# A change to a kernel

A Trainium2 kernel in raw Bass. Each change is traced through the code before it is run; then its result is given, and at the end why.

## The inputs

From the reference program:

~~~python
D_MODEL = 1024
BATCH = 1
SEQ = 1024
DEPTH = 2
N_ATTN_HEADS = 8
HEAD_DIM = 64
ATTN_WIDTH = N_ATTN_HEADS * HEAD_DIM
CONV_CHANNELS = D_MODEL - ATTN_WIDTH
MIX_WIDTH = ATTN_WIDTH + CONV_CHANNELS
IN_PROJ_WIDTH = 3 * ATTN_WIDTH + 2 * CONV_CHANNELS
CONV_WIDTH = 31
DILATED_PATTERNS = ((128, 1), (512, 4), (2048, 16))
MAX_DILATION = 16
BLOCK = 128
ROPE_THETA = 10000.0
D_FF = 2816
FFN_CONV_WIDTH = 3
EPS = 1e-6
NEG_INF = -1e30
POS_OFFSET_MAX = 4096
kernel_name = "hybrid_dilated_attn_conformer_convffn"
_drawn_inputs = setup_inputs
def setup_inputs(seed: int = 0) -> dict:
    key = jax.random.key(seed)
    ks = jax.random.split(key, 18)
    f32 = jnp.float32
    nrm = lambda k, shape, scale: jax.random.normal(k, shape, f32) * scale
    x = jax.random.normal(ks[0], (BATCH, SEQ, D_MODEL), f32)
    offsets = jax.random.randint(ks[1], (BATCH, 1), 0, POS_OFFSET_MAX, dtype=jnp.int32)
    positions = (offsets + jnp.arange(SEQ, dtype=jnp.int32)[None, :]).astype(jnp.int32)
    return {
        "x": x,
        "positions": positions,
        "mix_norm_gain": 1.0 + nrm(ks[2], (DEPTH, D_MODEL), 0.02),
        "w_in": nrm(ks[3], (DEPTH, D_MODEL, IN_PROJ_WIDTH), D_MODEL ** -0.5),
        "q_norm_gain": 1.0 + nrm(ks[4], (DEPTH, HEAD_DIM), 0.02),
        "k_norm_gain": 1.0 + nrm(ks[5], (DEPTH, HEAD_DIM), 0.02),
        "conv_dw_kernel": nrm(ks[6], (DEPTH, CONV_WIDTH, CONV_CHANNELS), CONV_WIDTH ** -0.5),
        "conv_dw_bias": nrm(ks[7], (DEPTH, CONV_CHANNELS), 0.02),
        "conv_ln_gain": 1.0 + nrm(ks[8], (DEPTH, CONV_CHANNELS), 0.02),
        "conv_ln_bias": nrm(ks[9], (DEPTH, CONV_CHANNELS), 0.02),
        "w_out": nrm(ks[10], (DEPTH, MIX_WIDTH, D_MODEL), MIX_WIDTH ** -0.5),
        "ffn_norm_gain": 1.0 + nrm(ks[11], (DEPTH, D_MODEL), 0.02),
        "w_up": nrm(ks[12], (DEPTH, D_MODEL, 2 * D_FF), D_MODEL ** -0.5),
        "ffn_dw_kernel": nrm(ks[13], (DEPTH, FFN_CONV_WIDTH, 2 * D_FF), FFN_CONV_WIDTH ** -0.5),
        "ffn_dw_bias": nrm(ks[14], (DEPTH, 2 * D_FF), 0.02),
        "w_down": nrm(ks[15], (DEPTH, D_FF, D_MODEL), D_FF ** -0.5),
    }
def setup_inputs(seed=0):
    import zlib
    import numpy as np
    out = dict(_drawn_inputs(seed))
    spreads = {}
    factors = {'mix_norm_gain': 3.887,
     'q_norm_gain': 8.0,
     'k_norm_gain': 8.0,
     'conv_ln_gain': 4.141,
     'conv_ln_bias': 4.359,
     'ffn_norm_gain': 2.908,
     'ffn_dw_bias': 2.895}
    for name, (base, spread) in spreads.items():
        noise = np.random.default_rng([zlib.crc32(name.encode()), seed]).standard_normal(out[name].shape)
        drawn = base * np.exp(spread * noise) if base else spread * noise
        out[name] = __import__('jax').numpy.asarray(drawn.astype(out[name].dtype))
    for name, factor in factors.items():
        out[name] = (out[name] * factor).astype(out[name].dtype)
    return out
~~~

## The kernel

This version passes the check below. Parts that the changes do not touch are left out, as marked.

~~~python
from contextlib import ExitStack
import numpy as np
import concourse.bass as bass
import concourse.mybir as mybir
F32 = mybir.dt.float32
F32R = mybir.dt.float32r
I32 = mybir.dt.int32
ALU = mybir.AluOpType
ACT = mybir.ActivationFunctionType
AX = mybir.AxisListType
P = 128
D_MODEL = 1024
SEQ = 1024
DEPTH = 2
HEADS = 8
HEAD_DIM = 64
ATTN = HEADS * HEAD_DIM
CONV_CH = D_MODEL - ATTN
TAPS = 31
PATTERNS = ((128, 1), (512, 4), (2048, 16))
ROPE_THETA = 10000.0
D_FF = 2816
FFN_TAPS = 3
EPS = 1e-6
NEG = -1e30
SCALE = HEAD_DIM ** -0.5
KT = D_MODEL // P
TB = SEQ // P
BANK = 512
CT = CONV_CH // P
PAIRS = HEADS // 2
HALF = HEAD_DIM // 2
HPT = P // HALF
QKG = 2 * HEADS // HPT
FT = D_FF // P
GROUPS = FT // 2
U_V = 2 * CT + 2 * QKG
U_OUT = U_V + PAIRS
U_FFN = U_OUT + KT
UNITS = U_FFN + 3 * FT
M_PROJ, M_SCORE = 0, U_OUT
M_OUT = M_SCORE + HEADS * TB
M_UP = M_OUT + 2 * KT
MM = M_UP + 2 * FT
STAT_B = 2 + QKG + 2
SMALL = 2 + QKG + 1
B_QK, B_MEAN, B_LN, B_NORM2 = 1, 1 + QKG, 2 + QKG, 3 + QKG
S_QK, S_LN, S_NORM2 = 1, 1 + QKG, 2 + QKG
SQ_ADDS = KT // 2 - 1
QK_STORES = 16 * 4 * HPT * QKG
STEPS = HEADS * TB
O_AT = 22
BLOCKS = (0, 7, 1, 6, 2, 5, 3, 4)
DOWN = GROUPS * KT
X_UPD = 2 * KT + DOWN
C_PAR = TAPS + 3
F_PAR = FFN_TAPS + 1
assert CT == QKG
TAPS_AT = (1, 0, 1, 0, 1, 1, 1, 1)
def tap_schedule():
    slots = {"own": (0,) * 4}
    for i in range(CT - 1):
        tiles = (i, i - 1) if i else (i, i)
        slots[i, "value"], slots[i, "gate"] = (tiles * 2)[:4], (tiles * 4)[:8 if i == 1 else 5]
        slots[i, "norm"] = (tiles * 2)[:4 if i == 2 else 0]
        slots[i, "rope"], slots[i, "read"] = (i + 1, i), (i + 1, i) * 3
    slots["v0"], slots["v1"], slots["v2"] = (CT - 1, CT - 2) * 2, ((CT - 1, CT - 2) * 4)[:7], (0, 1, 0, 1)
    done = [sum(tiles.count(c) for tiles in slots.values()) for c in range(CT)]
    slots["steps"] = sum(((c,) * (TAPS - 1 - done[c]) for c in range(CT)), ())
    order, last = [], {}
    for slot, tiles in slots.items():
        for c in tiles:
            j, ahead = (order[last[c]][2] + 1, last[c]) if c in last else (1, None)
            last[c] = len(order)
            order.append((slot, c, j, ahead))
    return order, last
TAP_ORDER, TAP_LAST = tap_schedule()
N_TAPS = len(TAP_ORDER)
assert N_TAPS == CT * (TAPS - 1)
STEP_TAPS = [n for n in range(N_TAPS) if TAP_ORDER[n][0] == "steps"]
assert HEADS * sum(TAPS_AT) >= len(STEP_TAPS)
QK_COPY = {(2 + 4 * g if g else 0) + half: 2 * g + half for g in range(QKG) for half in range(2)}
def turn_schedule():
    fills = []
    for n in range(STEPS + 9):
        if 2 <= n < STEPS + 2:
            qb = BLOCKS[(n - 2) % TB]
            for a in range(0, qb + 1, 4):
                fills.append((n, "p", n - 2, a, min(a + 4, qb + 1)))
        for half in range(2):
            first = n - O_AT - 2 * half
            if first >= 0 and first % (2 * TB) == 0:
                fills.append((n, "o", first // (2 * TB), half, None))
    return fills
FILLS = turn_schedule()
PT = len(FILLS)
assert PT % 2 == 0
LAST_FILL = [max(i for i, f in enumerate(FILLS) if f[1] == "p" and f[2] == n) for n in range(STEPS)]
def reduction_parts():
    rest, parts = 2 * np.pi, []
    for bits in (8, 8, 12):
        e = np.floor(np.log2(rest)) + 1 - bits
        part = float(np.floor(rest / 2.0 ** e) * 2.0 ** e)
        parts.append(part)
        rest -= part
    return parts + [float(np.float32(rest))]
def trunk(nc, xT, positions, weights, gains, qk_gains, conv_par, ffn_par, inv_freq, mask, outT):
    ctx = ExitStack()
    with ctx:
        def sb(name, shape, dt=F32, to=ctx):
            return to.enter_context(nc.sbuf_tensor(name, shape, dt))
        def sem(name):
            return ctx.enter_context(nc.semaphore(name))
        x = sb("x", [P, KT, SEQ])
        x_hi = sb("x_hi", [P, KT, SEQ], F32R)
        x_lo = sb("x_lo", [P, KT, SEQ], F32R)
# ... lines 117 to 122 left out
        rinv = sb("rinv", [P, SEQ])
# ... lines 124 to 129 left out
        cpar = sb("cpar", [P, DEPTH * CT, C_PAR])
# ... lines 131 to 135 left out
        freq = small[:, 3 * TB + 4:3 * TB + 5]
        eps_ms = sb("eps_ms", [P, TB])
        q_first, k_hh_first, k_ll_first = (sb(n, [P, SEQ], F32R) for n in ("q_first", "k_hh_first", "k_ll_first"))
        v_third = sb("v_third", [P, SEQ])
        mixer = ExitStack()
        y = sb("y", [P, CT, SEQ], to=mixer)
        u_pad = sb("u_pad", [P, CT, TAPS - 1 + SEQ], to=mixer)
        squares1 = [y[:, c, :] for c in range(CT)] + [u_pad[:, c, 0:SEQ] for c in range(CT)]
        proj = ExitStack()
        m2 = sb("m2", [P, SEQ], to=proj); m4 = sb("m4", [P, SEQ], to=proj)
        o1 = sb("o1", [P, SEQ], to=proj); o2 = sb("o2", [P, SEQ], to=proj)
        tg = sb("tg", [P, SEQ], to=proj); ta = sb("ta", [P, SEQ], to=proj)
        sa = sb("sa", [P, SEQ], to=proj); sb_ = sb("sb_", [P, SEQ], to=proj)
        v_raw = (o1, ta, tg, ta)
        y_sum = u_pad[:, 0, 0:SEQ]
        rope_angle, rope_turns = m4[:, 0:SEQ // HPT], m4[:, SEQ // HPT:2 * SEQ // HPT]
        rope_s, rope_c = o1[:, 0:SEQ // HPT], o1[:, SEQ // HPT:2 * SEQ // HPT]
        rope_pos = m2[:, 0:SEQ // HPT]
        proj.close()
        attn = ExitStack()
        q_st = [q_first[:], x_hi[:, PAIRS, :]]
# ... lines 157 to 178 left out
        mm = [ctx.enter_context(nc.psum_tensor(f"mm{i}", [P, 2 * BANK], F32)) for i in range(2)]
        aux = [ctx.enter_context(nc.psum_tensor(f"aux{i}", [P, 2 * BANK], F32)) for i in range(2)]
        stat_b, stat_s = aux
        o_nat = rinv[:].rearrange("p (b c) -> p b c", b=TB)
        rope_scratch = nc.dram_tensor("rope_scratch", (2, HPT, HALF, SEQ // HPT), F32, kind="Internal").ap()
        qk_scratch = nc.dram_tensor("qk_scratch", (2 * HEADS, 2, 2, HALF, SEQ), F32, kind="Internal").ap()
# ... lines 185 to 194 left out
        mm_full = sem("mm_full")
        mm_read = sem("mm_read")
# ... lines 197 to 205 left out
        conv_u = sem("conv_u"); conv_first = sem("conv_first"); tap_done = sem("tap_done")
# ... lines 207 to 226 left out
        N_PARAMS = 4
        quarter = SEQ // HPT
        def at(l, per_layer, base, step=0, i=0):
            return l * per_layer + i * step + base
        def up_unit(g, n):
            return n if g == 0 else 6 * g - 2 + n
        def ffn_slot(f):
            return (f + 2) % 4
        def down_unit(g):
            return 8 + 6 * g if g < GROUPS - 1 else 3 * FT - 2
        def raw_count(l, base, step=0, i=0):
            return (l * (UNITS // 2) + i * (step // 2) + (base // 2 + 1)) * 16
        def plain(eng):
            eng.sem_inc(waits_passed, 1)
        block = ctx.enter_context(nc.Block())
        @block.sync
        def _(sp):
            sp.dma_start(w_raw[0][:], weights[0, 0]).then_inc(raw_loaded[0], 16)
            sp.dma_start(gain[:], gains).then_inc(const_loaded, 16)
# ... lines 246 to 253 left out
            for dst, src in ((qkg, qk_gains), (cpar, conv_par), (fpar, ffn_par), (logcount, mask)):
                sp.dma_start(dst[:], src).then_inc(params_loaded, 16)
            for l in range(DEPTH):
                def load(slot, base, step=0, i=0):
                    sp.wait_ge(weights_split, at(l, UNITS, base + 1, step, i))
                    sp.dma_start(w_raw[slot][:], weights[l, i * step + base]).then_inc(raw_loaded[slot], 16)
                def load_pair(base, step=0, i=0):
                    load(0, base, step, i)
                    load(1, base + 1, step, i)
                def store_qk(g):
                    for part, tiles, done in ((0, (m2, m4), qk_hi), (1, (o1, o2), qk_lo)):
                        for n, o in enumerate(tiles):
                            sp.wait_ge(done, at(l, 2 * QKG, 1 + n, 2, g))
                            for h in range(HPT):
                                sp.dma_start(qk_scratch[g * HPT + h, part, n],
                                             o[h * HALF:(h + 1) * HALF, :]).then_inc(qk_stored, 16)
                def load_head(b, h):
                    def rows(which, *part):
                        src = qk_scratch[(which * HEADS + h,) + part]
                        return src.rearrange("n d s -> (n d) s" if part else "a n d s -> (a n d) s")
                    sp.dma_start(q_st[b].bitcast(F32), rows(0)).then_inc(head_loaded[b], 16)
                    for half in (slice(0, HEAD_DIM), slice(HEAD_DIM, P)):
                        sp.dma_start(k_hh[b][half, :].bitcast(F32), rows(1, 0)).then_inc(head_loaded[b], 16)
                        sp.dma_start(k_ll[b][half, :].bitcast(F32), rows(1, 1)).then_inc(head_loaded[b], 16)
# ... lines 278 to 314 left out
            def split_product(acc, w, operand, start, stop):
                wh, wl = w
                xh, xl = operand
                last = None
                for n, (a, b) in enumerate(((wh, xh), (wh, xl), (wl, xh))):
                    for half in range(2):
                        cols = slice(half * BANK, (half + 1) * BANK)
                        last = pe.matmul(acc[:, cols], a, b[:, cols], start=start and n == 0, stop=stop and n == 2)
                return last
# ... lines 324 to 339 left out
                def sums(sources, rhs, n, s0, step=0, i=0):
                    pe.wait_ge(small_read, at(l, SMALL, s0 + 1, step, i))
                    for b in range(TB):
                        for src in sources:
                            last = pe.matmul(stat_s[:, b * n:(b + 1) * n], src[:, b * P:(b + 1) * P], rhs,
                                             start=src is sources[0], stop=src is sources[-1])
                    last.then_inc(small_full, 1)
                def spread(wide, s0, b0, step=0, i=0):
                    pe.wait_ge(widened, at(l, SMALL, s0 + 1, step, i))
                    pe.wait_ge(statb_read, at(l, STAT_B, b0 + 1, step, i))
                    for b in range(TB):
                        last = pe.transpose(stat_b[:, b * P:(b + 1) * P], wide[:, b * P:(b + 1) * P], ident[:])
                    last.then_inc(statb_full, 1)
                def norm_sums(squares, norm, s0):
                    pe.wait_ge(sq_added2, at(l, 2, norm + 1))
                    sums((squares[KT // 2],), ones[:, 0:1], 1, s0)
# ... lines 356 to 390 left out
                def turn_v(t):
                    pe.wait_ge(mm_read, at(l, MM, U_V + t + 3))
                    if t == 0:
                        pe.wait_ge(small_read, at(l, SMALL, S_LN + 1))
                    else:
                        pe.wait_ge(v_turned, at(l, PAIRS, t))
                    src = v_raw[t]
                    for b in range(TB):
                        last = pe.transpose(stat_s[:, b * P:(b + 1) * P], src[:, b * P:(b + 1) * P], ident[:])
                    last.then_inc(v_turn_full, 1)
# ... lines 401 to 448 left out
                def out_part(u, b, which, k0):
                    pe.wait_ge(weights_split, at(l, UNITS, U_OUT + u + 3))
                    pe.wait_ge(mm_read, at(l, MM, M_OUT + 2 * u + b + 1))
                    for k in which:
                        cols = slice((b * 4 + k) * P, (b * 4 + k + 1) * P)
                        last = split_product(mm[b], (w_hi[u % 2][:, cols], w_lo[u % 2][:, cols]),
                                             (x_hi[:, k0 + k, :], x_lo[:, k0 + k, :]), k == 0, k == 3)
                    if k == 3:
                        last.then_inc(mm_full, 1)
# ... lines 458 to 486 left out
                def ln_sums():
                    pe.wait_ge(ln_added, at(l, CT - 1, CT - 1))
                    pe.wait_ge(o_read, at(l, HEADS, HEADS + 2))
                    sums((tg[:],), ones[:, 0:1], 1, S_LN)
# ... lines 491 to 502 left out
                def up(g, n, j=0, **more):
                    unit(ffn_slot(up_unit(g, n)), n % 2, U_FFN + up_unit(g, n), M_UP + 4 * g + n, 12, 8, j, **more)
                def down(g, j=0):
                    f = down_unit(g)
                    pe.wait_ge(weights_split, at(l, UNITS, U_FFN + f + 4, 12, j))
                    pe.wait_ge(hidden_ready, at(l, FT, 2 * g + 3, 4, j))
                    for m in range(KT):
                        pe.wait_ge(down_read, at(l, DOWN, g * KT + m + 1, 2 * KT, j))
                        cols = slice(m * P, (m + 1) * P)
                        for k in range(2):
                            s = ffn_slot(f + k)
                            last = split_product(aux[m % 2], (w_hi[s][:, cols], w_lo[s][:, cols]),
                                                 (h_hi[g % 2][:, k, :], h_lo[g % 2][:, k, :]), k == 0, k == 1)
                        last.then_inc(down_full, 1)
# ... lines 517 to 550 left out
        def _(act):
# ... lines 552 to 558 left out
            for l in range(DEPTH):
                def hi(slot, base, step=0, i=0):
                    raw = base % 2
                    act.wait_ge(raw_loaded[raw], raw_count(l, base, step, i))
                    act.activation(w_hi[slot][:], w_raw[raw][:], ACT.Copy).then_inc(w_hi_ready, 1)
                def unit_done(mbase, mstep=0, i=0):
                    act.wait_ge(mm_full, at(l, MM, mbase + 1, mstep, i))
                def small_mean(width, s0, count, step=0, i=0, eps=EPS):
                    act.wait_ge(small_full, at(l, SMALL, s0 + 1, step, i))
                    if s0 == 0:
                        act.activation(eps_ms[:], stat_s[:, 0:width], ACT.Copy, bias=EPS * EPS, scale=EPS / count)
                    act.activation(small[:, 0:width], stat_s[:, 0:width], ACT.Copy, bias=eps,
                                   scale=1.0 / count).then_inc(small_read, 1)
                def widen(wide, n, s0, step=0, i=0):
                    act.wait_ge(pow_done, at(l, SMALL, s0 + 1, step, i))
                    act.activation(wide[:].rearrange("p (g w) -> p g w", g=TB * n),
                                   small[:, 0:TB * n].unsqueeze(2).broadcast_to([P, TB * n, P // n]),
                                   ACT.Copy).then_inc(widened, 1)
                def split_x(norm, t, updates):
                    act.wait_ge(x_updated, at(l, X_UPD, updates + t + 1))
                    act.activation(x_hi[:, t, :], x[:, t, :], ACT.Copy, scale=gain[:, l * 2 + norm, t:t + 1]
                                   ).then_inc(x_hi_ready, 1)
                def square(norm, t, squares):
                    if t >= KT - 2:
                        act.wait_ge(sq_added, at(l, 2 * SQ_ADDS, norm * SQ_ADDS + t - KT + 3))
                    act.activation(squares[t], x[:, t, :], ACT.Square).then_inc(x_sq, 1)
                hi(0, 0)
# ... lines 586 to 592 left out
                def read_rinv(b0):
                    act.wait_ge(statb_full, at(l, STAT_B, b0 + 1))
                    act.activation(rinv[:], stat_b[:], ACT.Copy).then_inc(statb_read, 1)
                def conv_gate(c, mbase, i=0):
                    act.wait_ge(mm_read, at(l, MM, mbase + 3, 4, i))
                    act.activation(o2[:], o2[:], ACT.Sigmoid).then_inc(gate_sig, 1)
                def conv_first_tap(c):
                    act.wait_ge(conv_u, at(l, CT, 1, 1, c))
                    act.activation(y[:, c, :], u_pad[:, c, 0:SEQ], ACT.Identity, bias=cpar[:, l * CT + c, TAPS:TAPS + 1],
                                   scale=cpar[:, l * CT + c, 0:1]).then_inc(conv_first, 1)
                def qk_read(half, mbase, i=0):
                    unit_done(mbase + half, 4, i)
                    act.activation((ta, tg)[half][:], mm[half][:], ACT.Copy)
                    act.activation((sa, sb_)[half][:], mm[half][:], ACT.Square).then_inc(qk_copied, 1)
                    hi(half, mbase + half + 2, 4, i)
                def qk_norm(i):
                    small_mean(TB * HPT, S_QK, HEAD_DIM, 1, i, eps=0.0)
                    widen(sb_, HPT, S_QK, 1, i)
                def qk_split(i):
                    for n, (m, o) in enumerate(((m2, o1), (m4, o2))):
                        act.wait_ge(qk_roped, at(l, 2 * QKG, 1 + n, 2, i))
                        act.activation(m[:].bitcast(F32R), o[:], ACT.Copy).then_inc(qk_hi, 1)
                small_mean(TB, 0, D_MODEL)
                qk_read(0, 0)
# ... lines 617 to 619 left out
                if l == 0:
# ... lines 621 to 624 left out
                    for table, src in enumerate((rope_s, rope_c)):
                        act.dma_start(rope_scratch[table].rearrange("c f q -> (c f) q"), src).then_inc(rope_stored, 16)
                act.wait_ge(params_loaded, 16 * N_PARAMS)
                unit_done(2)
# ... lines 629 to 644 left out
                def read_turned_v(t):
                    act.wait_ge(v_turn_full, at(l, PAIRS, t + 1))
                    if t == 3:
                        act.wait_ge(qk_stored, at(l, QK_STORES, QK_STORES + 16))
                    act.activation(v_home[t], stat_s[:], ACT.Copy).then_inc(v_turned, 1)
# ... lines 650 to 661 left out
                def exps(n):
                    h, qb = n // TB, BLOCKS[n % TB]
                    s = sc[n % 3][:, 0:(qb + 1) * P]
                    act.wait_ge(mm_read, at(l, MM, M_SCORE + n + 3))
                    if n % TB == 0:
                        act.wait_ge(o_read, at(l, HEADS, h + 1))
                    act.activation(s, s, ACT.Exp, bias=neg_max[:, n % 4:n % 4 + 1], scale=-1.0,
                                   accum_out=row_sum[:, h % 2, qb:qb + 1]).then_inc(exp_done, 1)
                def read_turn(f):
# ... lines 671 to 673 left out
                    if kind == "p":
# ... lines 675 to 678 left out
                        act.activation(pT[which % 2][:, a:z, :], bank[:, 0:(z - a) * P].rearrange(
                            "p (k q) -> p k q", q=P), ACT.Copy).then_inc(pt_read[f % 2], 1)
                    else:
                        act.activation(x_hi[:, which, a * BANK:(a + 1) * BANK], bank, ACT.Copy).then_inc(o_hi, 1)
                        act.activation(o_nat[:, a * 4:(a + 1) * 4, :], bank.rearrange("p (b c) -> p b c", c=P),
                                       ACT.Copy).then_inc(pt_read[f % 2], 1)
                for n in range(STEPS + 9):
                    for f in range(PT):
# ... lines 687 to 697 left out
                def out_done(u):
                    unit_done(M_OUT + 2 * u + 1)
                    hi(u % 2, U_OUT + u + 2)
                for c in range(CT):
                    act.wait_ge(ln_centered, at(l, CT, c + 1))
                    if c >= 2:
                        act.wait_ge(ln_added, at(l, CT - 1, max(1, c - 2)))
                    act.activation((sa, sb_)[c % 2][:], y[:, c, :], ACT.Square).then_inc(ln_sq, 1)
                out_done(0)
# ... lines 707 to 710 left out
                for c in range(CT):
                    act.wait_ge(ln_scaled, at(l, CT, c + 1))
                    act.activation(y[:, c, :], y[:, c, :], ACT.Silu, bias=cpar[:, l * CT + c, TAPS + 2:TAPS + 3],
                                   scale=cpar[:, l * CT + c, TAPS + 1:TAPS + 2]).then_inc(ln_act, 1)
                out_done(2)
                for c in range(CT):
                    act.wait_ge(ln_act, at(l, CT, c + 1))
                    act.activation(x_hi[:, PAIRS + c, :], y[:, c, :], ACT.Copy).then_inc(ln_hi, 1)
                out_done(3)
                out_done(4)
                out_done(5)
                for t in range(4):
                    split_x(1, t, 2 * KT)
                    square(1, t, squares2)
# ... lines 725 to 739 left out
                read_rinv(B_NORM2)
                def up(g, n, j=0, ahead=4):
                    f, q, t = up_unit(g, n), 4 * g + n, 2 * g + n // 2
                    unit_done(M_UP + q, 8, j)
                    if ahead:
                        hi(ffn_slot(f + ahead), U_FFN + f + ahead, 12, j)
                    u, c = ((ug, cg), (uv, cv))[n % 2]
                    act.wait_ge(mm_read, at(l, MM, M_UP + q + 3, 8, j))
                    if n % 2:
                        act.wait_ge(hidden_ready, at(l, FT, t + 1, 4, j))
# ... lines 750 to 755 left out
                    else:
                        act.wait_ge(hidden_f32, at(l, FT, t + 1, 4, j))
                        act.activation(h_hi[g % 2][:, n // 2, :], cv[:], ACT.Copy).then_inc(hidden_hi, 1)
                for n in range(4):
                    up(0, n, ahead=3 if n < 3 else 0)
# ... lines 761 to 769 left out
        def _(dve):
# ... lines 771 to 784 left out
            def rope_angles():
                dve.wait_ge(positions_loaded, 16 * (HPT + 1))
                ang, turns = rope_angle, rope_turns
                dve.tensor_copy(ang, rope_pos.bitcast(I32))
                dve.drain()
                dve.tensor_scalar(ang, ang, freq, None, ALU.mult)
                dve.drain()
                for dst, shift in ((rope_s, 0.0), (rope_c, 0.25)):
                    dve.tensor_scalar(turns, ang, 1.0 / (2 * np.pi), shift, ALU.mult, ALU.add)
                    dve.drain()
                    dve.tensor_scalar(turns, turns, 12582912.0, None, ALU.add)
                    dve.drain()
                    dve.tensor_scalar(turns, turns, 12582912.0, None, ALU.subtract)
                    dve.drain()
                    src = ang
                    for part in reduction_parts():
                        dve.scalar_tensor_tensor(dst, turns, -part, src, ALU.mult, ALU.add)
                        dve.drain()
                        src = dst
                    if shift:
                        dve.tensor_scalar(dst, dst, float(np.pi / 2), None, ALU.add)
                        dve.drain()
                    dve.tensor_scalar(dst, dst, 3.1415925, -3.1415925, ALU.min, ALU.max)
                    dve.drain()
                dve.sem_inc(rope_reduced, 1)
            dve.wait_ge(const_loaded, 16)
            plain(dve)
            for l in range(DEPTH):
                def lo(slot, base, step=0, i=0):
                    dve.wait_ge(w_hi_ready, at(l, UNITS, base + 1, step, i))
                    dve.tensor_tensor(w_lo[slot][:], w_raw[base % 2][:], w_hi[slot][:].bitcast(F32),
                                      ALU.subtract).then_inc(weights_split, 1)
                def add_to_x(m, buf, full, read, fbase, per, fstep=0, i=0, layer=l):
                    dve.wait_ge(full, at(layer, per, fbase + 1, fstep, i))
                    t = x[:, m, :]
                    dve.tensor_tensor(t, t, buf[:], ALU.add).then_inc(read, 1)
                    dve.drain().then_inc(x_updated, 1)
                def split_x(norm, t):
                    dve.wait_ge(x_hi_ready, at(l, 2 * KT, norm * KT + t + 1))
                    dve.scalar_tensor_tensor(x_lo[:, t, :], x[:, t, :], gain[:, l * 2 + norm, t:t + 1],
                                             x_hi[:, t, :].bitcast(F32), ALU.mult, ALU.subtract).then_inc(x_split, 1)
                def scaled(dst, buf, mbase, mstep=0, i=0):
                    dve.wait_ge(mm_full, at(l, MM, mbase + 1, mstep, i))
                    dve.tensor_tensor(dst, mm[buf][:], rinv[:], ALU.mult).then_inc(mm_read, 1)
                def add_square(t, squares, norm):
                    dve.wait_ge(x_sq, at(l, 2 * KT, norm * KT + t + 1))
                    dve.tensor_tensor(squares[KT // 2], squares[KT // 2], squares[t], ALU.add)
                    dve.drain()
                    if t == KT - 1:
                        dve.wait_ge(sq_added, at(l, 2 * SQ_ADDS, (norm + 1) * SQ_ADDS))
                        dve.tensor_tensor(squares[KT // 2], squares[KT // 2], squares[0], ALU.add).then_inc(sq_added2, 1)
                        dve.drain()
                def first_splits(t):
                    split_x(0, t)
                    if t > KT // 2 + 1:
                        add_square(t - 1, squares1, 0)
                def add_first_square(t):
                    dve.wait_ge(x_sq, t + 1)
                    dve.tensor_tensor(squares1[0], squares1[0], squares1[t], ALU.add).then_inc(sq_added, 1)
                    dve.drain()
                if l == 0:
# ... lines 846 to 858 left out
                            lo(1, 1)
                        else:
                            first_splits(m - 1)
                    first_splits(KT - 1)
                    add_square(KT - 1, squares1, 0)
                def tap(n):
                    slot, c, j, ahead = TAP_ORDER[n]
                    if ahead is None:
                        dve.wait_ge(conv_first, at(l, CT, c + 1))
                    else:
                        dve.wait_ge(tap_done, at(l, N_TAPS, ahead + 1))
                    dve.scalar_tensor_tensor(y[:, c, :], u_pad[:, c, j:j + SEQ], cpar[:, l * CT + c, j:j + 1], y[:, c, :],
                                             ALU.mult, ALU.add).then_inc(tap_done, 1)
                def taps(*slot):
                    for n in range(N_TAPS):
                        if TAP_ORDER[n][0] in (slot, slot[0]):
                            tap(n)
                def conv_value(c, m):
                    scaled(u_pad[:, c, TAPS - 1:], 0, m)
                    lo(0, m + 2)
                def conv_gate(c, m):
                    dve.wait_ge(qk_stored, at(l, QK_STORES, 16 + QK_STORES // QKG * max(c - 1, 0)))
                    scaled(o2[:], 1, m)
                    lo(1, m + 2)
                def conv_gated(c):
                    dve.wait_ge(gate_sig, at(l, CT, c + 1))
                    dve.tensor_tensor(u_pad[:, c, TAPS - 1:], u_pad[:, c, TAPS - 1:], o2[:], ALU.mult
                                      ).then_inc(conv_u, 1)
                def qk_norm(i):
                    dve.wait_ge(statb_full, at(l, STAT_B, 2, 1, i))
                    dve.scalar_tensor_tensor(ta[:], ta[:], qkg[:, l * QKG + i, 0:1], stat_b[:], ALU.mult, ALU.mult)
                    dve.scalar_tensor_tensor(tg[:], tg[:], qkg[:, l * QKG + i, 1:2], stat_b[:], ALU.mult,
                                             ALU.mult).then_inc(statb_read, 1)
                def qk_rope(i, read_v=None):
                    dve.wait_ge(qk_stored, at(l, QK_STORES, 16 + QK_STORES // QKG * i))
                    dve.wait_ge(statb_read, at(l, STAT_B, B_QK + i + 2))
                    dve.tensor_tensor(o1[:], ta[:], cos[:], ALU.mult)
                    dve.tensor_tensor(m2[:], tg[:], sin[:], ALU.mult).then_inc(rope_term, 1)
                    dve.wait_ge(conv_u, at(l, CT, min(i + 2, CT)))
                    dve.tensor_tensor(o2[:], tg[:], cos[:], ALU.mult)
                    dve.tensor_tensor(m4[:], ta[:], sin[:], ALU.mult).then_inc(rope_term, 1)
                    dve.wait_ge(rope_term, at(l, 2 * QKG, 2 * i + 1))
                    dve.tensor_tensor(o1[:], o1[:], m2[:], ALU.subtract).then_inc(qk_roped, 1)
                    dve.wait_ge(rope_term, at(l, 2 * QKG, 2 * i + 2))
                    if read_v:
                        read_v()
                    dve.tensor_tensor(o2[:], o2[:], m4[:], ALU.add).then_inc(qk_roped, 1)
                def qk_split(i):
                    for n, (m, o) in enumerate(((m2, o1), (m4, o2))):
                        dve.wait_ge(qk_hi, at(l, 2 * QKG, 1 + n, 2, i))
                        dve.tensor_tensor(o[:].bitcast(F32R), o[:], m[:], ALU.subtract).then_inc(qk_lo, 1)
                def qk_copies(g):
                    dve.wait_ge(qk_copied, at(l, 2 * QKG, 2 * g + 2))
                    dve.sem_inc(mm_read, 2)
                lo(0, 2)
                lo(1, 3)
                if l == 0:
                    rope_angles()
                qk_copies(0)
                dve.wait_ge(statb_read, at(l, STAT_B, 2))
                dve.memset(u_pad[:, :, 0:TAPS - 1], 0.0)
                dve.wait_ge(params_loaded, 16 * N_PARAMS)
                conv_value(0, 2)
                conv_gate(0, 3)
                conv_gated(0)
                taps("own")
                dve.wait_ge(rope_loaded, 2 * HPT * 16)
                plain(dve)
                for i in range(QKG - 1):
                    taps(i, "value")
# ... lines 929 to 931 left out
                    taps(i, "gate")
                    conv_gate(i + 1, 5 + 4 * i)
                    taps(i, "norm")
# ... lines 935 to 937 left out
                    taps(i, "rope")
                    qk_split(i)
                    lo(0, 8 + 4 * i)
                    taps(i, "read")
                    lo(1, 9 + 4 * i)
                def v_read(t):
                    scaled(v_raw[t][:], t % 2, U_V + t)
                taps("v0")
# ... lines 946 to 949 left out
                taps("v1")
                qk_norm(QKG - 1)
                lo(1, U_V + 3)
                dve.wait_ge(v_turn_full, at(l, PAIRS, 1))
                qk_rope(QKG - 1, read_v=lambda: v_read(1))
                qk_split(QKG - 1)
                v_read(2)
                lo(0, U_V + 4)
                taps("v2")
                dve.wait_ge(v_turn_full, at(l, PAIRS, 2))
                v_read(3)
                def add_mask(n):
                    keys = (BLOCKS[n % TB] + 1) * P
                    dve.wait_ge(mm_full, at(l, MM, M_SCORE + n + 1))
                    if n == 2:
                        dve.wait_ge(qk_stored, at(l, QK_STORES, QK_STORES + 16))
                    if n >= 3:
                        dve.wait_ge(pt_full, at(l, PT, LAST_FILL[n - 3] + 1))
                    plain(dve)
                    dve.tensor_tensor_reduce(sc[n % 3][:, 0:keys], mm[n % 2][:, 0:keys],
                                             logcount[:, SEQ - keys:SEQ], -SCALE, 3e38, ALU.add, ALU.min,
                                             neg_max[:, n % 4:n % 4 + 1]).then_inc(mm_read, 1)
                def read_turn(f):
                    n, kind, which, a, z = FILLS[f]
                    if kind == "p":
                        return
                    fills = [g for g in range(f + 1) if g % 2 == f % 2]
                    dve.wait_ge(pt_read[f % 2], at(l, PT // 2, len(fills) + 1))
                    out = (slice(None), which, slice(a * BANK, (a + 1) * BANK))
                    dve.tensor_tensor(x_lo[out], rinv[:, a * BANK:(a + 1) * BANK], x_hi[out].bitcast(F32),
                                      ALU.subtract)
                    dve.drain().then_inc(o_split, 1)
                def read_out(h):
                    hh = h % 2
                    dve.wait_ge(step_done, at(l, STEPS, (h + 1) * TB))
                    dve.reciprocal(row_rec, row_sum[:, hh, :])
                    dve.drain()
                    dve.tensor_tensor(o_nat[:, :, hh * HEAD_DIM:(hh + 1) * HEAD_DIM],
                                      stat_s[:, hh * BANK:(hh + 1) * BANK].rearrange("p (b c) -> p b c", b=TB),
                                      row_rec.unsqueeze(2).broadcast_to([P, TB, HEAD_DIM]),
                                      ALU.mult).then_inc(o_read, 1)
                step_taps = list(STEP_TAPS)
                for n in range(STEPS + 9):
# ... lines 993 to 1003 left out
                def out_add(u, parts=range(2)):
                    for b in parts:
                        add_to_x(u % 4 * 2 + b, mm[b], mm_full, mm_read, M_OUT + 2 * u + b, MM)
                dve.wait_ge(statb_full, at(l, STAT_B, B_MEAN + 1))
                for c in range(CT):
                    dve.scalar_tensor_tensor(y[:, c, :], stat_b[:], -1.0 / CONV_CH, y[:, c, :], ALU.mult,
                                             ALU.add).then_inc(ln_centered, 1)
                    if c == 1:
                        out_add(0, [0])
# ... lines 1013 to 1019 left out
                for c in range(CT):
                    dve.tensor_tensor(y[:, c, :], y[:, c, :], rinv[:], ALU.mult).then_inc(ln_scaled, 1)
                out_add(2, [1])
                lo(0, U_OUT + 4)
                for c in range(CT):
                    dve.wait_ge(ln_hi, at(l, CT, c + 1))
                    dve.tensor_tensor(x_lo[:, PAIRS + c, :], y[:, c, :], x_hi[:, PAIRS + c, :].bitcast(F32),
                                      ALU.subtract).then_inc(mix_conv, 1)
                for u in range(3, 6):
                    out_add(u)
                    lo(u % 2, U_OUT + 2 + u)
                for t in range(2):
                    split_x(1, t)
# ... lines 1033 to 1049 left out
                dve.wait_ge(statb_read, at(l, STAT_B, B_NORM2 + 2))
                def up(g, n, j=0, ahead=4, between=()):
                    f, q, t = up_unit(g, n), 4 * g + n, 2 * g + n // 2
                    between = list(between)
                    def other_work():
                        if between:
                            between.pop(0)()
# ... lines 1057 to 1080 left out
                def down(g, m, j=0):
                    return lambda: add_to_x(m, aux[m % 2], down_full, down_read, g * KT + m, DOWN, 2 * KT, j)
# ... lines 1083 to 1110 left out
                def rsqrt(width, s0, step=0, i=0):
                    pool.wait_ge(small_read, at(l, SMALL, s0 + 2, step, i))
                    pool.tensor_tensor(small[:, 0:width], small[:, 0:width], neghalf[:].broadcast_to([P, width]),
                                       ALU.pow).then_inc(pow_done, 1)
                def add_squares(squares, norm):
                    for t in range(1, KT // 2):
                        pool.wait_ge(x_sq, at(l, 2 * KT, norm * KT + t + 1))
                        pool.tensor_tensor(squares[0], squares[0], squares[t], ALU.add).then_inc(sq_added, 1)
                        pool.drain()
# ... lines 1120 to 1147 left out
        which, grp = divmod(c, HEADS // HPT)
# ... lines 1149 to 1156 left out
def _tiles(w, cols):
    n = len(cols)
    t = w[:, cols].reshape(KT, P, n, P)
    return t.transpose(2, 1, 0, 3).reshape(n, P, KT * P)
def _per_channel(a, tiles):
    d, n, _ = a.shape
    return np.ascontiguousarray(a.reshape(d, n, tiles, P).transpose(3, 0, 2, 1).reshape(P, d * tiles, n))
def _logcount():
    dist = np.arange(P)[:, None] + SEQ - P - np.arange(SEQ)[None, :]
    count = sum(((dist >= 0) & (dist % d == 0) & (dist <= w)).astype(np.int64) for w, d in PATTERNS)
    return np.where(count > 0, np.log(np.maximum(count, 1)) / SCALE, NEG).astype(np.float32)
def kernel(x, positions, mix_norm_gain, w_in, q_norm_gain, k_norm_gain, conv_dw_kernel, conv_dw_bias, conv_ln_gain,
# ... lines 1169 to 1198 left out
    ins = {
        "xT": a["x"][0].T, "positions": a["positions"].reshape(SEQ), "weights": weights, "gains": gains,
        "qk_gains": qk, "conv_par": conv_par, "ffn_par": ffn_par, "inv_freq": np.tile(freq, HPT)[:, None],
# ... lines 1202 to 1205 left out
    aps = {k: nc.dram_tensor(k, v.shape, mybir.dt.from_np(v.dtype), kind="ExternalInput").ap() for k, v in ins.items()}
    out = nc.dram_tensor("outT", (D_MODEL, SEQ), F32, kind="ExternalOutput").ap()
# ... lines 1208 to 1211 left out
~~~

## The check

Each version is built for the chip and then run in the instruction-level simulator with its race detector on. The run must end, and the outputs must be finite and agree with the reference within bounds. A version can fail by a data race, a semaphore race, a deadlock, NaN or inf, wrong values, a read of memory that it has not written, or a refusal by the build. The simulator fills memory that was never written with NaN and refuses most reads of bytes that still belong to an earlier tile.

## Change 1, to the kernel above

~~~diff
--- before.py
+++ after.py
@@ -56,27 +56,42 @@
 C_PAR = TAPS + 3
 F_PAR = FFN_TAPS + 1
 assert CT == QKG
-TAPS_AT = (1, 0, 1, 0, 1, 1, 1, 1)
+TAPS_AT = (1, 1, 1, 0, 1, 1, 1, 1)
+HALF_SEQ = SEQ // 2
+HALF_LEN = HALF_SEQ + (TAPS - 1) // 2
+EVEN_TAPS, ODD_TAPS = (TAPS + 1) // 2, TAPS // 2
+def tap_chain():
+    chain = [("sum", i) for i in range(1, EVEN_TAPS - 1)] + [("diff", 0), ("sum", EVEN_TAPS - 1), ("diff", 1)]
+    for i in range(EVEN_TAPS):
+        chain += [("odd", i)] * (i < ODD_TAPS) + [("even", i)]
+    return chain
 def tap_schedule():
-    slots = {"own": (0,) * 4}
+    slots = {"own": (0,) * 6}
     for i in range(CT - 1):
         tiles = (i, i - 1) if i else (i, i)
-        slots[i, "value"], slots[i, "gate"] = (tiles * 2)[:4], (tiles * 4)[:8 if i == 1 else 5]
-        slots[i, "norm"] = (tiles * 2)[:4 if i == 2 else 0]
-        slots[i, "rope"], slots[i, "read"] = (i + 1, i), (i + 1, i) * 3
-    slots["v0"], slots["v1"], slots["v2"] = (CT - 1, CT - 2) * 2, ((CT - 1, CT - 2) * 4)[:7], (0, 1, 0, 1)
+        slots[i, "value"], slots[i, "gate"] = (tiles * 4)[:7], (tiles * 8)[:15 if i == 1 else 9]
+        slots[i, "norm"] = (tiles * 4)[:8 if i == 2 else 0]
+        slots[i, "rope"], slots[i, "read"] = (i + 1, i) * 2, (i + 1, i) * 5
+    slots["v0"], slots["v1"], slots["v2"] = (CT - 1, CT - 2) * 4, ((CT - 1, CT - 2) * 7)[:13], (0, 1) * 4
+    chain = tap_chain()
     done = [sum(tiles.count(c) for tiles in slots.values()) for c in range(CT)]
-    slots["steps"] = sum(((c,) * (TAPS - 1 - done[c]) for c in range(CT)), ())
-    order, last = [], {}
+    slots["steps"] = sum(((c,) * (len(chain) - done[c]) for c in range(CT)), ())
+    order, at = [], {}
     for slot, tiles in slots.items():
         for c in tiles:
-            j, ahead = (order[last[c]][2] + 1, last[c]) if c in last else (1, None)
-            last[c] = len(order)
-            order.append((slot, c, j, ahead))
-    return order, last
+            kind, i = op = chain[sum(c == other for _, other, _, _ in order)]
+            before = {"sum": [("sum", i - 1)], "diff": [("sum", EVEN_TAPS - 1), ("diff", 0)] if i else [],
+                      "even": [("even", i - 1)] if i else [("sum", EVEN_TAPS - 1), ("diff", 0), ("odd", 0)],
+                      "odd": [("odd", i - 1)] if i else [("sum", EVEN_TAPS - 1), ("diff", 1)]}[kind]
+            ahead = [at[c, b] for b in before if (c, b) in at]
+            if op == ("diff", 0) and c:
+                ahead.append(at[c - 1, ("diff", 1)])
+            at[c, op] = len(order)
+            order.append((slot, c, op, max(ahead) if ahead else None))
+    return order, [max(n for n, tap in enumerate(order) if tap[1] <= c) for c in range(CT)]
 TAP_ORDER, TAP_LAST = tap_schedule()
 N_TAPS = len(TAP_ORDER)
-assert N_TAPS == CT * (TAPS - 1)
+assert N_TAPS == CT * len(tap_chain())
 STEP_TAPS = [n for n in range(N_TAPS) if TAP_ORDER[n][0] == "steps"]
 assert HEADS * sum(TAPS_AT) >= len(STEP_TAPS)
 QK_COPY = {(2 + 4 * g if g else 0) + half: 2 * g + half for g in range(QKG) for half in range(2)}
@@ -139,15 +154,17 @@
         v_third = sb("v_third", [P, SEQ])
         mixer = ExitStack()
         y = sb("y", [P, CT, SEQ], to=mixer)
-        u_pad = sb("u_pad", [P, CT, TAPS - 1 + SEQ], to=mixer)
-        squares1 = [y[:, c, :] for c in range(CT)] + [u_pad[:, c, 0:SEQ] for c in range(CT)]
+        u_all = sb("u_all", [P, (2 * CT + 1) * HALF_LEN], to=mixer)
+        u_half = u_all[:].rearrange("p (a s) -> p a s", s=HALF_LEN)
+        taps_sum = sb("taps_sum", [P, CT, EVEN_TAPS], to=mixer)
+        squares1 = [y[:, c, :] for c in range(CT)] + [u_all[:, 2 * c * HALF_LEN:2 * c * HALF_LEN + SEQ] for c in range(CT)]
         proj = ExitStack()
         m2 = sb("m2", [P, SEQ], to=proj); m4 = sb("m4", [P, SEQ], to=proj)
         o1 = sb("o1", [P, SEQ], to=proj); o2 = sb("o2", [P, SEQ], to=proj)
         tg = sb("tg", [P, SEQ], to=proj); ta = sb("ta", [P, SEQ], to=proj)
         sa = sb("sa", [P, SEQ], to=proj); sb_ = sb("sb_", [P, SEQ], to=proj)
         v_raw = (o1, ta, tg, ta)
-        y_sum = u_pad[:, 0, 0:SEQ]
+        y_sum = u_all[:, 0:SEQ]
         rope_angle, rope_turns = m4[:, 0:SEQ // HPT], m4[:, SEQ // HPT:2 * SEQ // HPT]
         rope_s, rope_c = o1[:, 0:SEQ // HPT], o1[:, SEQ // HPT:2 * SEQ // HPT]
         rope_pos = m2[:, 0:SEQ // HPT]
@@ -236,6 +253,18 @@
             return 8 + 6 * g if g < GROUPS - 1 else 3 * FT - 2
         def raw_count(l, base, step=0, i=0):
             return (l * (UNITS // 2) + i * (step // 2) + (base // 2 + 1)) * 16
+        def u_even(c):
+            return u_half[:, 2 * c, :]
+        def u_odd(c):
+            return u_half[:, 2 * c + 1, :]
+        def u_diff(c):
+            return u_half[:, 2 * c - 2 if c else 2 * CT, :]
+        def u_gated(c):
+            return u_half[:, 2 * c:2 * c + 2, HALF_LEN - HALF_SEQ:]
+        def by_parity(tile):
+            return tile.rearrange("p (s q) -> p q s", q=2)
+        def halves(tile):
+            return tile.rearrange("p (q s) -> p q s", q=2)
         def plain(eng):
             eng.sem_inc(waits_passed, 1)
         block = ctx.enter_context(nc.Block())
@@ -598,8 +627,8 @@
                     act.activation(o2[:], o2[:], ACT.Sigmoid).then_inc(gate_sig, 1)
                 def conv_first_tap(c):
                     act.wait_ge(conv_u, at(l, CT, 1, 1, c))
-                    act.activation(y[:, c, :], u_pad[:, c, 0:SEQ], ACT.Identity, bias=cpar[:, l * CT + c, TAPS:TAPS + 1],
-                                   scale=cpar[:, l * CT + c, 0:1]).then_inc(conv_first, 1)
+                    act.activation(y[:, c, 0:HALF_SEQ], u_odd(c)[:, 0:HALF_SEQ], ACT.Identity,
+                                   bias=cpar[:, l * CT + c, TAPS:TAPS + 1], scale=taps_sum[:, c, 0:1]).then_inc(conv_first, 1)
                 def qk_read(half, mbase, i=0):
                     unit_done(mbase + half, 4, i)
                     act.activation((ta, tg)[half][:], mm[half][:], ACT.Copy)
@@ -715,7 +744,8 @@
                 out_done(2)
                 for c in range(CT):
                     act.wait_ge(ln_act, at(l, CT, c + 1))
-                    act.activation(x_hi[:, PAIRS + c, :], y[:, c, :], ACT.Copy).then_inc(ln_hi, 1)
+                    act.activation(x_hi[:, PAIRS + c, :].rearrange("p (s q) -> p s q", q=2),
+                                   y[:, c, :].rearrange("p (q s) -> p s q", q=2), ACT.Copy).then_inc(ln_hi, 1)
                 out_done(3)
                 out_done(4)
                 out_done(5)
@@ -826,6 +856,9 @@
                 def scaled(dst, buf, mbase, mstep=0, i=0):
                     dve.wait_ge(mm_full, at(l, MM, mbase + 1, mstep, i))
                     dve.tensor_tensor(dst, mm[buf][:], rinv[:], ALU.mult).then_inc(mm_read, 1)
+                def scaled_halves(dst, buf, mbase):
+                    dve.wait_ge(mm_full, at(l, MM, mbase + 1))
+                    dve.tensor_tensor(dst, by_parity(mm[buf][:]), by_parity(rinv[:]), ALU.mult).then_inc(mm_read, 1)
                 def add_square(t, squares, norm):
                     dve.wait_ge(x_sq, at(l, 2 * KT, norm * KT + t + 1))
                     dve.tensor_tensor(squares[KT // 2], squares[KT // 2], squares[t], ALU.add)
@@ -862,28 +895,39 @@
                     first_splits(KT - 1)
                     add_square(KT - 1, squares1, 0)
                 def tap(n):
-                    slot, c, j, ahead = TAP_ORDER[n]
+                    slot, c, (kind, i), ahead = TAP_ORDER[n]
                     if ahead is None:
                         dve.wait_ge(conv_first, at(l, CT, c + 1))
                     else:
                         dve.wait_ge(tap_done, at(l, N_TAPS, ahead + 1))
-                    dve.scalar_tensor_tensor(y[:, c, :], u_pad[:, c, j:j + SEQ], cpar[:, l * CT + c, j:j + 1], y[:, c, :],
-                                             ALU.mult, ALU.add).then_inc(tap_done, 1)
+                    y_even, y_odd = y[:, c, 0:HALF_SEQ], y[:, c, HALF_SEQ:SEQ]
+                    if kind == "diff":
+                        if i == 0:
+                            op = dve.tensor_tensor(u_diff(c), u_even(c), u_odd(c), ALU.subtract)
+                        else:
+                            op = dve.tensor_tensor(u_odd(c)[:, 0:HALF_LEN - 1], u_even(c)[:, 1:], u_odd(c)[:, 0:HALF_LEN - 1],
+                                                   ALU.subtract)
+                    else:
+                        src = u_diff(c) if kind == "even" else u_odd(c)
+                        par = taps_sum[:, c, i:i + 1] if kind == "sum" else cpar[:, l * CT + c, 2 * i + (kind == "odd"):
+                                                                                2 * i + (kind == "odd") + 1]
+                        op = dve.scalar_tensor_tensor(y_odd if kind == "odd" else y_even, src[:, i:i + HALF_SEQ], par,
+                                                      y_odd if kind == "odd" and i else y_even, ALU.mult, ALU.add)
+                    op.then_inc(tap_done, 1)
                 def taps(*slot):
                     for n in range(N_TAPS):
                         if TAP_ORDER[n][0] in (slot, slot[0]):
                             tap(n)
                 def conv_value(c, m):
-                    scaled(u_pad[:, c, TAPS - 1:], 0, m)
+                    scaled_halves(u_gated(c), 0, m)
                     lo(0, m + 2)
                 def conv_gate(c, m):
                     dve.wait_ge(qk_stored, at(l, QK_STORES, 16 + QK_STORES // QKG * max(c - 1, 0)))
-                    scaled(o2[:], 1, m)
+                    scaled_halves(halves(o2[:]), 1, m)
                     lo(1, m + 2)
                 def conv_gated(c):
                     dve.wait_ge(gate_sig, at(l, CT, c + 1))
-                    dve.tensor_tensor(u_pad[:, c, TAPS - 1:], u_pad[:, c, TAPS - 1:], o2[:], ALU.mult
-                                      ).then_inc(conv_u, 1)
+                    dve.tensor_tensor(u_gated(c), u_gated(c), halves(o2[:]), ALU.mult).then_inc(conv_u, 1)
                 def qk_norm(i):
                     dve.wait_ge(statb_full, at(l, STAT_B, 2, 1, i))
                     dve.scalar_tensor_tensor(ta[:], ta[:], qkg[:, l * QKG + i, 0:1], stat_b[:], ALU.mult, ALU.mult)
@@ -916,8 +960,12 @@
                     rope_angles()
                 qk_copies(0)
                 dve.wait_ge(statb_read, at(l, STAT_B, 2))
-                dve.memset(u_pad[:, :, 0:TAPS - 1], 0.0)
+                dve.memset(u_half[:, 0:2 * CT, 0:HALF_LEN - HALF_SEQ], 0.0)
                 dve.wait_ge(params_loaded, 16 * N_PARAMS)
+                conv_taps = cpar[:, l * CT:(l + 1) * CT, 0:2 * EVEN_TAPS].rearrange("p c (i q) -> p c i q", q=2)
+                dve.tensor_copy(taps_sum[:, :, ODD_TAPS:EVEN_TAPS], conv_taps[:, :, ODD_TAPS:EVEN_TAPS, 0])
+                dve.tensor_tensor(taps_sum[:, :, 0:ODD_TAPS], conv_taps[:, :, 0:ODD_TAPS, 0], conv_taps[:, :, 0:ODD_TAPS, 1],
+                                  ALU.add)
                 conv_value(0, 2)
                 conv_gate(0, 3)
                 conv_gated(0)
@@ -1023,7 +1071,9 @@
                 lo(0, U_OUT + 4)
                 for c in range(CT):
                     dve.wait_ge(ln_hi, at(l, CT, c + 1))
-                    dve.tensor_tensor(x_lo[:, PAIRS + c, :], y[:, c, :], x_hi[:, PAIRS + c, :].bitcast(F32),
+                    natural = [tile.rearrange("p (s q) -> p s q", q=2)
+                               for tile in (x_lo[:, PAIRS + c, :], x_hi[:, PAIRS + c, :].bitcast(F32))]
+                    dve.tensor_tensor(natural[0], y[:, c, :].rearrange("p (q s) -> p s q", q=2), natural[1],
                                       ALU.subtract).then_inc(mix_conv, 1)
                 for u in range(3, 6):
                     out_add(u)
~~~

### Trace

1. The diff in order.
   - `TAPS_AT` goes from six ones to seven. `HALF_SEQ` = 512, `HALF_LEN` = 527, `EVEN_TAPS` = 16, `ODD_TAPS` = 15. `tap_chain`, the slot counts, dependencies and `TAP_LAST` are new.
   - `u_pad` becomes `u_all`/`u_half` (9 slots of 527). `taps_sum` [128, 4, 16] is added; `squares1` and `y_sum` are re-based.
   - Helper views are added.
   - `conv_first_tap` writes only the first half of `y`.
   - `x_hi` and `x_lo` for the conv tiles are written in natural order, through views that re-interleave the halves of `y`.
   - `scaled_halves`, `tap`, `conv_value`, `conv_gate` and `conv_gated` work on halves. The pad memset changes, and `taps_sum` gets two DVE writes.

2. Algebra. With E[s] = pad[2s] and O[s] = pad[2s+1], y[2s] = Σ k[2i]E[s+i] + Σ k[2i+1]O[s+i], and y[2s+1] = Σ k[2i]O[s+i] + Σ k[2i+1]E[s+i+1]. The code forms S = Σ(k[2i]+k[2i+1])O[s+i], then adds k[2i](E−O)[s+i] for even outputs and k[2i+1](E[s+i+1]−O[s+i]) for odd ones. Both expand to the right sums. The bias enters once, in the first tap, and reaches the odd half because `odd` 0 takes `y_even` as its addend.

3. Bounds. `sum` and `even` reach i = 15, so 15 + 512 = 527, the slot length. `odd` reaches 14 + 512 = 526, exactly the length `diff` 1 writes. The pads are 15 zeros in each of slots 0 to 7, thirty values per tile, as before. `u_gated` is [128, 2, 512] from column 15, matching `by_parity`. `squares1` ends at 6·527 + 1024 = 4186 of 4743.

4. `taps_sum`. `conv_taps` takes 32 columns; column 31 is the bias, at (i = 15, q = 1). The add uses i < 15 only, and the copy takes i = 15, q = 0, which is k[30]. All 16 entries are written after the `params_loaded` wait and before any tap. ACT reads entry 0 after `conv_u`, a later DVE completion; VectorE's queue is strict FIFO by the Trainium skill's PSUM page. The same skill's VectorE page warns that the per-op DRAIN does not make a same-engine read-after-write safe. Here the first DVE reader, `sum` 1, waits on `conv_first`, which ACT raises after `conv_u`, so completion is enforced.

5. Can `tap_schedule` stop at import? The chain has 14 + 1 + 1 + 1 + 31 = 48 operations, `diff` 0 at position 14 and `diff` 1 at 16. Counts per tile (0, 1, 2, 3):
   - after own: 6, 0, 0, 0;
   - after i = 0: 6+7+9+2+5 = 29 and 2+5 = 7;
   - i = 1: value gives 32, 11; gate gives 39, 19; rope and read take tile 1 to 26 and tile 2 to 7;
   - i = 2: value gives tile 1 29, tile 2 11; gate gives 33, 16; norm gives 37, 20; rope and read give tile 2 27, tile 3 7;
   - v0: tile 2 31, tile 3 11; v1: 37, 18; v2: tiles 0 and 1 at 43 and 41.

   `at[c - 1, ("diff", 1)]` exists every time: tile 0 has 29 before tile 1 gets its fifteenth, tile 1 has at least 29 before tile 2's, tile 2 at least 31 before tile 3's. The remainders are 5 + 7 + 11 + 30 = 53, and the capacity is 8·7 = 56. The assertions hold.

6. Does issue order match the numbering? The dictionary order is own, then value, gate, norm, rope, read per i, then v0, v1, v2, steps. The `taps` calls run in that order, so `tap_done` at n+1 names the right instruction.

7. Is the reuse of an even slot safe? `diff` 0 of tile 1 writes slot 0, which is `u_even(0)`. Its last reader is `diff` 1 of tile 0, and `ahead.append(at[c - 1, ("diff", 1)])` waits for that. After that tile 0 reads only `u_odd(0)` and slot 8. Tile 3 writes slot 4 by the same rule. `conv_value(c)` writes slots 2c and 2c+1, which no smaller tile's `diff` touches. Slot reuse closes.

8. Other hazards of the chain.
   - `diff` 1 overwrites `u_odd` in place, with input and output at the same index. It waits for the larger of `sum` 15 and `diff` 0, and `sum` 15 is later; FIFO completion covers the others. ACT's read of `u_odd` precedes `conv_first`.
   - `odd` 0 waits on `diff` 1, after `sum` 15, and fills `y_odd` before any reader.
   - `even` 0 overwrites the sum that `odd` 0 reads and waits on `odd` 0.
   - Later `odd` and `even` operations each wait on their predecessor.

   Every wait names an earlier DVE instruction or ACT's `conv_first`; no cycle arises in the printed order.

9. Is `y_sum` overwritten too early? It spans slot 0 and part of slot 1, and slot 0 is now `u_diff(1)`. The old last tap of tile 0 would not cover it. The new `TAP_LAST[c]` takes the maximum over tiles up to c, so entry 1 covers tiles 0 and 1. The adding engine's lines are left out; a first sum of tiles 0 and 1 would have to wait on entry 1.

10. Sequence order. `y` is now evens then odds. Mean, variance, `rinv` and Silu act per position in that same permuted order, so they agree. `x_hi` is written as natural (s, q) from `y` (q, s), and `x_lo` uses the same views; the out projection therefore sees natural order. `o2` is halved the same way as the value, and Sigmoid is elementwise.

11. Operand legality. `by_parity` of `mm` is a PSUM read with one PSUM input, fp32; the second input, `rinv`, is in SBUF. Later dimensions step inside the partition, and all operands start at partition 0. `taps_sum[:, c, i:i+1]` is a [128, 1] fp32 scalar. Nothing here breaks a rule.

12. Space. `u_all` grows from 16864 to 18972 bytes and `taps_sum` adds 256: 2364 bytes per partition. The total cannot be formed because several allocations are left out. The layout is plainly tight, so a refusal remains possible.

13. The growth of 2364 bytes also moves the projection and attention buffers relative to any FFN overlay. At layer 1, `taps_sum` and slot 8 are written after the `statb_read` wait. That hangs on norm sums of a fully updated `x`, hence on all `down` products. FFN allocation lines are left out.

14. Weighing. No fault is found in the printed lines. The riskiest new access is `diff` 0 overwriting the preceding tile's even half, closed by the append on `diff` 1; the widened `TAP_LAST` protects `y_sum`. The residue is unseen space and the omitted users of `TAP_LAST`. The forecast is a pass, with a build refusal for space the main alternative.

Verdict before the run: it passes the check (chance of passing: 80 in 100).

### Result

The version passed the check. It also gave the right result on a Trainium2 chip.

## Why change 1 passed

A near version failed with a data race:

~~~text
RaceCondition: Single-core race (core 0)
WRITE(u_all) without proper synchronization with prior op READ(u_all) which is DVE instruction #70, but this WRITE is only synchronized with DVE instructions through #69.
Prior Instruction I-10571 : DVE TensorScalarPtr wait:S[tap_done]>=14 out=[dt.float32@y_set:[[4096, 128], [1, 512]]] in=[dt.float32@u_all_set+542:[[4743, 128], [1, 512]], dt.float32@taps_sum_set+15:[[64, 128], [1, 1]], dt.float32@y_set:[[4096, 128], [1, 512]]] op0=AluOpType.mult reverse0=False op1=AluOpType.add reverse1=False apply_transpose=False is_tensor_scalar_addr=False is_scalar_tensor_tensor=True is_tensor_tensor_scan=False negate_second_output=False  update:S[tap_done]++1
[cut]
~~~

From that version to this one:

~~~diff
--- before.py
+++ after.py
@@ -62,5 +62,5 @@
 EVEN_TAPS, ODD_TAPS = (TAPS + 1) // 2, TAPS // 2
 def tap_chain():
-    chain = [("sum", i) for i in range(1, EVEN_TAPS)] + [("diff", 0), ("diff", 1)]
+    chain = [("sum", i) for i in range(1, EVEN_TAPS - 1)] + [("diff", 0), ("sum", EVEN_TAPS - 1), ("diff", 1)]
     for i in range(EVEN_TAPS):
         chain += [("odd", i)] * (i < ODD_TAPS) + [("even", i)]
@@ -81,8 +81,10 @@
         for c in tiles:
             kind, i = op = chain[sum(c == other for _, other, _, _ in order)]
-            before = {"sum": [("sum", i - 1)], "diff": [],
+            before = {"sum": [("sum", i - 1)], "diff": [("sum", EVEN_TAPS - 1), ("diff", 0)] if i else [],
                       "even": [("even", i - 1)] if i else [("sum", EVEN_TAPS - 1), ("diff", 0), ("odd", 0)],
                       "odd": [("odd", i - 1)] if i else [("sum", EVEN_TAPS - 1), ("diff", 1)]}[kind]
             ahead = [at[c, b] for b in before if (c, b) in at]
+            if op == ("diff", 0) and c:
+                ahead.append(at[c - 1, ("diff", 1)])
             at[c, op] = len(order)
             order.append((slot, c, op, max(ahead) if ahead else None))
~~~

The easiest place to break is `("diff", 1)`, which overwrites `u_odd(c)` in place, the bytes that earlier taps on the same engine read.

The near version's message names the prior read: input `u_all_set+542`, scalar `taps_sum_set+15`, wait `S[tap_done]>=14`. Since 542 = 527 + 15, that is tap `("sum", 15)` of tile 0, reading elements 542 to 1053. The write is cut off, but the code leaves only `("diff", 1)` of tile 0, which covers 527 to 1052. Between that read and `("odd", 0)`, whose wait covers the read, the gate slot issues only `("diff", 0)` and `("diff", 1)` of tile 0, and `("diff", 0)` writes from 8·527 = 4216 and cannot overlap.

In that version `"diff": []` left `ahead` at `None`, so the tap waited only on `conv_first`, already met. Nothing after the read's own wait covered the read, hence "only synchronized with DVE instructions through #69".

Here `[("sum", EVEN_TAPS - 1), ("diff", 0)] if i else []` supplies the wait. Tile 0's taps 14, 15 and 16 are `diff` 0, `sum` 15 and `diff` 1, so `diff` 1 waits for `tap_done` of 16. `ahead.append(at[c - 1, ("diff", 1)])` also puts a wait before the write to the reused even slot; no printed message shows a race there.

The rule comes from the message: the race detector does not take queue order alone as ordering an overwrite after an earlier read on DVE. What the near version does on the chip: not run.

The trace in hindsight. The forecast was right. Step 8 decided it: `diff` 1 "waits for the larger of sum 15 and diff 0", and the wait for `sum` 15 is the one that the near version lacked when its `diff` 1 raced with that read. Step 7 closes the slot reuse through the append.

The recount agrees: 48 operations per tile, 53 left over against a capacity of 56, and growth of 2108 + 256 = 2364 bytes.

Step 9 (who waits on `TAP_LAST`), step 12 (total space) and step 13 (the FFN overlay) rested on left-out lines, as did the issue of the `steps` taps in step 6. The pass settles that the build found space and that the checker saw no race there. The chip run gave the right result.

To carry over. When a chain of taps starts to overwrite its own input in place, list every earlier reader of those bytes, on the same engine too, and check that the overwriting instruction's wait count covers the last one.
